# A change to a kernel

A Trainium2 kernel in raw Bass. Each change is traced through the code before it is run; then its result is given, and at the end why.

## The inputs

From the reference program:

~~~python
D_MODEL = 1024
BATCH = 1
SEQ = 1024
DEPTH = 1
DEC_BATCH = 1
DEC_SEQ = 64
PAST_LEN = 2048
CHUNK = 64
Q_BLOCK = 128
A_HEADS = 8
NOPE_DIM = 64
ROPE_DIM = 32
V_DIM = 64
Q_LORA = 384
KV_LORA = 256
ROPE_THETA = 10000.0
SM_SCALE = (NOPE_DIM + ROPE_DIM) ** -0.5
R_HEADS = 8
R_HEAD_DIM = 64
R_WIDTH = R_HEADS * R_HEAD_DIM
DECAY_LORA = 64
AAA_LORA = 64
GATE_LORA = 128
RW_COLS = 3 * R_WIDTH + DECAY_LORA + AAA_LORA + GATE_LORA
MLA_COLS = Q_LORA + KV_LORA + ROPE_DIM
IN_COLS = MLA_COLS + RW_COLS
D_MIX = A_HEADS * V_DIM + R_WIDTH
D_FF = -(-8 * D_MODEL // (3 * 256)) * 256
RMS_EPS = 1e-6
LNX_EPS = 64e-5
kernel_name = 'hybrid_mla_rwkv7_stream_step'
~~~

The reference program's inputs, by name, type and shape:

~~~text
x_prompt: float32 [1, 1024, 1024]
x_sample: float32 [1, 64, 1024]
c_prompt: float32 [1, 1024]
c_sample: float32 [1, 1024]
cache_ckv: float32 [1, 1, 2048, 256]
cache_krope: float32 [1, 1, 2048, 32]
state_wkv: float32 [1, 1, 8, 64, 64]
state_shift: float32 [1, 1, 1792]
ada_w: float32 [1, 1024, 6144]
ada_b: float32 [1, 6144]
norm_g: float32 [1, 4, 1024]
w_in: float32 [1, 1024, 2464]
q_norm_g: float32 [1, 384]
kv_norm_g: float32 [1, 256]
w_uq: float32 [1, 384, 768]
w_uk: float32 [1, 256, 8, 64]
w_uv: float32 [1, 256, 8, 64]
rw_mu: float32 [1, 1792]
rw_w0: float32 [1, 512]
rw_w2: float32 [1, 64, 512]
rw_a0: float32 [1, 512]
rw_a2: float32 [1, 64, 512]
rw_g2: float32 [1, 128, 512]
rw_kk: float32 [1, 512]
rw_ka: float32 [1, 512]
rw_rk: float32 [1, 8, 64]
lnx_g: float32 [1, 512]
lnx_b: float32 [1, 512]
w_out: float32 [1, 1024, 1024]
w_gate: float32 [1, 1024, 2816]
w_up: float32 [1, 1024, 2816]
w_down: float32 [1, 2816, 1024]
~~~

## The kernel

This version passes the check below. Parts that the changes do not touch are left out, as marked.

~~~python
from contextlib import ExitStack, contextmanager
import numpy as np
import concourse.bass as bass
from concourse import mybir
F32 = mybir.dt.float32
F32R = mybir.dt.float32r
ALU = mybir.AluOpType
ACT = mybir.ActivationFunctionType
AX_X = mybir.AxisListType.X
P = 128
D = 1024
KD = D // P
TP = 1024
TS = 64
T = TP + TS
PAST = 2048
C = 64
HEADS = 8
PAIRS = HEADS // 2
DH = 64
ROPE = 32
QL, KVL = 384, 256
KQ, KKV = QL // P, KVL // P
RW = 512
KR = RW // P
# ... lines 26 to 29 left out
TM = T + 1
SAMPLE_COL = TP + 1
KEYS = T + PAST
# ... lines 33 to 37 left out
LEVELS = 6
# ... lines 39 to 43 left out
K_ALL = K_CS + T
# ... lines 45 to 47 left out
K_CHUNKS = CH + [(T + 512 * j, 512) for j in range(PAST // 512)]
V_GROUPS = [[0, 1, 2, 3], [4, 5, 6, 7], [8]] + [list(range(9 + 4 * j, 13 + 4 * j)) for j in range(4)]
PJOBS = 2 * (TP // P)
JOBS = PJOBS + 2
QTILES = JOBS // 2
# ... lines 53 to 69 left out
    tiles = jb // 2 + 1 if jb < PJOBS else 17
# ... lines 71 to 76 left out
EARLY, SLABS = 4, 12
WB = 6
class Steps:
    def __init__(self, eng, sem):
        self.eng, self.sem, self.base, self.n = eng, sem, 0, 0
    def mark(self, ins):
        ins.then_inc(self.sem, 1)
        self.n += 1
    def wait(self):
        self.eng.wait_ge(self.sem, self.base + self.n)
    def done(self, ins):
        self.mark(ins)
        self.wait()
    @contextmanager
    def loop(self, count, per):
        start = self.base + self.n
        count = count if isinstance(count, range) else range(count)
        with self.eng.Fori(count[0], count[-1] + 1) as i:
            self.base, self.n = (i * per + (start - count[0] * per) if per else start), 0
            yield i
            assert self.n == per, f"the body makes {self.n} steps, not {per}"
        self.base, self.n = start + len(count) * per, 0
def build(nc, d):
    with ExitStack() as ctx:
        def sem(name):
            return ctx.enter_context(nc.semaphore(name))
        def place(start, *tensors):
            out = []
            for name, shape, *dt in tensors:
                out.append(nc.alloc_sbuf_tensor_at(name, shape, dt[0] if dt else F32, offset=start))
                start += -(-int(np.prod(shape[1:])) * 4 // 32) * 32
            return *out, start
        (con, vec, mod, gains, cs_c, omm, oma, sh_out, sm, krope, rstd, WA) = place(
            17 * 1024,
            ("con", [P, K_ALL]), ("vec", [P, V_ALL]), ("mod", [P, 48, 2]),
            ("gains", [P, 4, 8, 2]),
            ("cs_c", [P, 8, 2]), ("omm", [P, 14]), ("oma", [P, 4]),
            ("sh_out", [P, 14, 2]), ("sm", [P, 3, 2]),
            ("krope", [P, T]), ("rstd", [P, T]))
        tile = [P, KD, P]
        wraw0, wraw1, whi0, whi1, wlo0, wlo1, R1 = place(
            WA, ("wraw0", tile), ("wraw1", tile), ("whi0", tile, F32R), ("whi1", tile, F32R), ("wlo0", tile, F32R), ("wlo1", tile, F32R))
        wraw, whi, wlo = [wraw0, wraw1], [whi0, whi1], [wlo0, wlo1]
# ... lines 120 to 126 stand in the diff
        assert end <= R2
        cq, ckv, raw0, raw1, mix, end = place(R2, ("cq", [P, KQ, T]), ("ckv", [P, KKV, T]), ("raw0", [P, TM + 1]), ("raw1", [P, TM + 1]),
                                              ("mix", [P, RW_TILES, TM]))
        raw = [raw0, raw1]
        assert end <= END
        RAW_AT = R2 + (KQ + KKV) * T * 4
        MIX_AT = RAW_AT + 2 * (-(-(TM + 1) * 4 // 32) * 32)
        lw, kk, bb, sqr, rn, w2a2, g2, end = place(R1, ("lw", [P, KR, TM]), ("kk", [P, KR, TM]), ("bb", [P, KR, TM]), ("sqr", [P, TM]),
                                                   ("rn", [P, TM]), ("w2a2", [P, RW]), ("g2", [P, RW]))
        assert end <= R2
        sl0, sl1, end = place(WA, ("sq_lat0", sq), ("sq_lat1", sq))
        sq_lat = [sl0, sl1]
        bn0, bn1, go0, go1, tmp, end = place(WA, ("bn0", [P, TM]), ("bn1", [P, TM]), ("go0", [P, TM]), ("go1", [P, TM]), ("tmp", [P, TM]))
        bonus, gout = [bn0, bn1], [go0, go1]
        assert end <= R1
        cum, pinc0, pneg, bk, ar0, vv, gm0, tt0, xt, bktm0, uv, st0, st1, rhs, end = place(
            WA, ("cum", [P, PAIRS, C + 1]), ("pinc0", [P, PAIRS, C + 1]), ("pneg", [P, PAIRS, C]), ("bk", [P, PAIRS, 2 * C]),
            ("ar0", [P, PAIRS, 2 * C]), ("vv", [P, PAIRS, 2, C]), ("gm0", [P, 2, PAIRS, 2 * C]),
            ("tt0", [P, 2, PAIRS, C]),
            ("xt", [P, PAIRS, C]), ("bktm0", [P, PAIRS, P]), ("uv", [P, PAIRS, P]), ("st0", [P, PAIRS, DH]), ("st1", [P, PAIRS, DH]),
            ("rhs", [P, PAIRS, C]))
        state = [st0, st1]
        assert end <= R1
        gm1, end = place(WA - T * 4, ("gm1", [P, 2, PAIRS, 2 * C]))
        assert end <= WA
        nlev, tt1, end = place(RAW_AT, ("nlev", [P, LEVELS, PAIRS, C]), ("tt1", [P, 2, PAIRS, C]))
        assert end <= MIX_AT
        past, kt0, kt1, qt0, qt1, vt, aw, pinc1, end = place(
            R1, ("past", [P, KKV, PAST]), ("kt0", [P, KEYS]), ("kt1", [P, KEYS]), ("qt0", [P, T]), ("qt1", [P, T]), ("vt", [P, 25, P]), ("aw", [P, 1280]),
            ("pinc1", [P, PAIRS, C + 1]))
        kt, qt = [kt0, kt1], [qt0, qt1]
        assert end <= R2
        ci0, ci1, yb0, yb1, vz0, vz1, ar1, bktm1, pr0, pr1, pt0, pt1, rt0, rt1, end = place(
            MIX_AT, ("ci0", [P, SF, PAIRS, C]), ("ci1", [P, SF, PAIRS, C]), ("yb0", [P, PAIRS, C]), ("yb1", [P, PAIRS, C]),
            ("vz0", [P, PAIRS, P]), ("vz1", [P, PAIRS, P]), ("ar1", [P, PAIRS, 2 * C]), ("bktm1", [P, PAIRS, P]),
            ("pr0", [P, TS + PAST]), ("pr1", [P, TS + PAST]), ("pt0", [P, 1088]), ("pt1", [P, 1088]), ("rt0", [P, 364]), ("rt1", [P, 364]))
        pinc, ar, gm, tt, bktm, vz = [pinc0, pinc1], [ar0, ar1], [gm0, gm1], [tt0, tt1], [bktm0, bktm1], [vz0, vz1]
        cin, ybuf, probs, pt, rtmp = [ci0, ci1], [yb0, yb1], [pr0, pr1], [pt0, pt1], [rt0, rt1]
        OATT_AT = (END - PAIRS * T * 4) // 32 * 32
        assert end <= OATT_AT
        oatt, _ = place(OATT_AT, ("oatt", [P, PAIRS, T]))
        yt, _ = place(R2, ("yt", [P, KR, T]))
        bon, gat, end = place(MIX_AT, ("bon", [P, KR, T]), ("gat", [P, KR, T]))
# ... lines 170 to 176 stand in the diff
        sq2 = [s0, s1]
        assert end <= END
        acc, ahi, alo, draw, dhi0, dhi1, dlo0, dlo1, sil0, sil1, sil2, end = place(
            R2, ("acc", [P, KD, T]), ("ahi", [P, 4, T], F32R), ("alo", [P, 4, T], F32R), ("draw", [P, D]),
            ("dhi0", [P, D], F32R), ("dhi1", [P, D], F32R), ("dlo0", [P, D], F32R), ("dlo1", [P, D], F32R),
            ("sil0", [P, 364]), ("sil1", [P, 364]), ("sil2", [P, 364]))
        dhi, dlo, sil = [dhi0, dhi1], [dlo0, dlo1], [sil0, sil1, sil2]
        assert end <= END
        x3, _ = place(R1, ("x3", [P, KD, T]))
        s0, s1, _ = place(R2 + KD * T * 4, ("sq3_0", sq), ("sq3_1", sq))
        sq3 = [s0, s1]
        ps = ctx.enter_context(nc.psum_tensor("ps", [P, 8, 512], F32))
        ident = con[:, K_IDENT:K_IDENT + P]
        ones = con[:, K_ONES:K_ONES + P]
        block64 = con[:, K_BLOCK:K_BLOCK + P]
        gmask = con[:, K_GMASK:K_GMASK + P]
        eye2 = con[:, K_EYE2:K_EYE2 + C]
        eps_rms = con[:, K_EPS:K_EPS + 1]
        eps_ln = con[:, K_EPS + 1:K_EPS + 2]
        zero = con[:, K_EPS + 2:K_EPS + 3]
        cs = con[:, K_CS:K_CS + T]
        const_in, vec_in = sem("const_in"), sem("vec_in")
# ... lines 199 to 205 stand in the diff
        w_in_sem = [sem(f"w_loaded{u}") for u in range(2)]
        w_hi, w_lo = sem("w_hi"), sem("w_lo")
        out_ready = [sem(f"out_ready{u}") for u in range(2)]
        bank_free = [sem(f"bank_free{u}") for u in range(2)]
        sq_ready, sq_used = sem("sq_ready"), sem("sq_used")
        root_ready, rstd_ready = sem("root_ready"), sem("rstd_ready")
        xn_ready, affine_done, hi_ready, lo_ready = sem("xn_ready"), sem("affine_done"), sem("hi_ready"), sem("lo_ready")
        v_step, s_step, g_step = sem("vector_step"), sem("scalar_step"), sem("pool_step")
        raw_zero, raw_ready, mix_done = sem("raw_zero"), sem("raw_ready"), sem("mix_done")
        shift_sent = sem("shift_sent")
        lora_in, lora_act, lora_mm, lora_ev = sem("lora_in"), sem("lora_act"), sem("lora_mm"), sem("lora_evicted")
        kk_raw, kk_sq, kk_mm, kk_root, pre_done = sem("kk_raw"), sem("kk_sq"), sem("kk_mm"), sem("kk_root"), sem("pre_done")
        state_in, state_ready = sem("state_in"), sem("state_ready")
        scan_out, bg_out = sem("scan_out"), sem("bg_out")
        bonus_sent, gate_sent = [sem(f"bonus_sent{u}") for u in range(2)], [sem(f"gate_sent{u}") for u in range(2)]
        bonus_raw, bonus_mm, bonus_done = sem("bonus_raw"), sem("bonus_mm"), sem("bonus_done")
        gate_mm, gate_ev = sem("gate_mm"), sem("gate_evicted")
        cin_in = [sem(f"cin_in{u}") for u in range(2)]
        y_sent = [sem(f"y_sent{u}") for u in range(2)]
        y_back, bg_back = sem("y_back"), sem("bg_back")
        c_cum, c_exp_a, c_exp, c_ab, c_k, c_v = sem("c_cum"), sem("c_exp_a"), sem("c_exp"), sem("c_ab"), sem("c_k"), sem("c_v")
        c_gmm, c_tr, c_gm, c_tm, c_lev = sem("c_gmm"), sem("c_tr"), sem("c_gm"), sem("c_tm"), sem("c_lev")
        c_xmm, c_xev, c_tmm, c_tev = sem("c_xmm"), sem("c_xev"), sem("c_tmm"), sem("c_tev")
        c_rmm, c_rev, c_umm, c_uev, c_ymm, c_yev, c_smm, c_sev = (sem(n) for n in (
            "c_rmm", "c_rev", "c_umm", "c_uev", "c_ymm", "c_yev", "c_smm", "c_sev"))
        c_uvv = sem("c_uvv")
        state_out = sem("state_out")
        mean_mm, yc_done, ysq_done, var_mm, y_root, y_norm, y_affine = (sem(n) for n in (
            "mean_mm", "yc_done", "ysq_done", "var_mm", "y_root", "y_norm", "y_affine"))
        rw_done = sem("rw_done")
        qkv_norm = sem("qkv_norm")
        past_in, aw_in = sem("past_in"), sem("aw_in")
        krope_put = sem("krope_put")
        ka_ev, kd_ev, kp_mm = sem("k_even_evicted"), sem("k_odd_evicted"), sem("k_mm")
        qp_mm, qa_ev, qd_ev = sem("q_mm"), sem("q_nope_evicted"), sem("q_rope_evicted")
        vp_mm, v_ev = sem("v_mm"), sem("v_evicted")
        s_mm, nmax, p_exp, p_norm = sem("scores_ready"), sem("negmax_ready"), sem("exp_ready"), sem("probs_ready")
        t_mm, t_ev, o_mm, o_ev = sem("probs_t_ready"), sem("probs_t_evicted"), sem("out_heads_ready"), sem("out_evicted")
        osplit_hi, osplit_lo = sem("osplit_hi"), sem("osplit_lo")
# ... lines 245 to 255 left out
        FF_M = OUT_M + KD // 2
# ... lines 257 to 261 left out
        def o_parts(h):
            return [(h[:, 0:KR, :], oatt[:, :, :]), (h[:, KR:KD, :], yt[:, :, :])]
# ... lines 264 to 267 left out
        def split_hi(act, m, u, first=False):
# ... lines 269 to 271 left out
            nc.scalar.copy(whi[u][:, :, :], wraw[u][:, :, :]).then_inc(w_hi, 1)
# ... lines 273 to 275 left out
        def project(pe, m, u, first=False, tokens=None):
            pe.wait_ge(w_lo, 2 * m + u + 1)
            for c, (a, n) in enumerate(CH):
# ... lines 279 to 283 left out
                for k in range(KD):
                    for w, x in ((whi, hhi), (whi, hlo), (wlo, hhi)):
                        mm = nc.tensor.matmul(out, w[u][:, k, :], x[:, k, a:a + n],
                                              start=(k == 0 and w is whi and x is hhi), stop=(k == KD - 1 and w is wlo))
                mm.then_inc(out_ready[u], 1)
        NORMS = {"n1": (KD, D), "q": (KQ, QL), "kv": (KKV, KVL), "m": (KD, D), "n2": (KD, D), "f": (KD, D)}
# ... lines 290 to 354 left out
        def _(sp):
            for u in range(2):
                sp.sem_inc(y_sent[u], 16)
            sp.dma_start(con[:, :], d["table"]).then_inc(const_in, 16)
            sp.dma_start(vec[:, :], d["vectors"]).then_inc(vec_in, 16)
            ada = d["ada_w"].rearrange("(k p) n -> p k n", p=P)
            for c in range(EARLY):
                if c < 3:
                    a, n = CH[c]
                    sp.dma_start(x1[:, :, a:a + n], d["x_t"].rearrange("(k p) t -> p k t", p=P)[:, :, a:a + n]).then_inc(x_in[c], 16)
# ... lines 365 to 379 left out
            def spill(field, j, row):
                sp.dma_start(d["scan"][0:CHUNKS, :, field, j, :].rearrange("c p t -> p c t"),
                             row[:, 0:TP].rearrange("p (c t) -> p c t", t=C)).then_inc(scan_out, 16)
                sp.dma_start(d["scan"][CHUNKS, :, field, j, :], row[:, SAMPLE_COL:TM]).then_inc(scan_out, 16)
            def spill_row(name, j, row, signal):
                sp.dma_start(d[name][j, :, 0:TP], row[:, 0:TP]).then_inc(signal, 16)
                sp.dma_start(d[name][j, :, TP:T], row[:, SAMPLE_COL:TM]).then_inc(signal, 16)
# ... lines 387 to 418 left out
            for e in range(2):
                sp.dma_start(kt[e][64:96, T:KEYS], d["krope_t"]).then_inc(past_in, 16)
# ... lines 421 to 445 left out
            sp.wait_ge(o_ev, QTILES * PAIRS + 1)
            load_slab = lambda n: sp.dma_start(late[n % 2][:, :, :], ada[:, :, 512 * n:512 * n + 512]).then_inc(late_in[n % 2], 16)
            load_slab(EARLY)
# ... lines 449 to 453 left out
            load_slab(EARLY + 1)
# ... lines 455 to 459 left out
            for n in range(EARLY + 2, SLABS):
                sp.wait_ge(slab_mm, n - 1)
                load_slab(n)
            sp.wait_ge(osplit_lo, 2)
            for c, (a, n) in enumerate(CH):
                sp.dma_start(x2[:, :, a:a + n], d["x_t"].rearrange("(k p) t -> p k t", p=P)[:, :, a:a + n]).then_inc(x2_in, 16)
            with sp.Fori(OUT_M + 1, FF_M) as m:
                for u in range(2):
                    load_weight(sp, m, u)
            for u in range(2):
                load_weight(sp, FF_M, u)
            for c, (a, n) in enumerate(CH):
                sp.wait_ge(x2_done, c + 1)
                sp.dma_start(d["x_mid"].rearrange("(k p) t -> p k t", p=P)[:, :, a:a + n], x2[:, :, a:a + n]).then_inc(x2_out, 16)
            sp.wait_ge(sq_used, first_piece["n2"] + 6)
            def load_down(g, u, first=False):
                if not first:
                    sp.wait_ge(d_lo, 2 * g + u)
                sp.dma_start(draw[:, :], d["w_down"][bass.ds((2 * g + u) * P, P), :]).then_inc(d_in, 16)
            load_weight(sp, FF_M + 1, 0)
            load_weight(sp, FF_M + 1, 1)
            load_down(0, 0, first=True)
            with sp.Fori(1, GROUPS) as g:
                for j in range(2):
                    for u in range(2):
                        load_weight(sp, 2 * g + FF_M + j, u)
                load_down(g - 1, 1)
                load_down(g, 0)
            load_down(GROUPS - 1, 1)
            for u in range(2):
                sp.wait_ge(out_ready[u], 3 * (FF_M + 2 * GROUPS))
            sp.wait_ge(x2_out, 48)
            sp.dma_start(x3[:, :, :], d["x_mid"].rearrange("(k p) t -> p k t", p=P)).then_inc(x3_in, 16)
            for c, (a, n) in enumerate(CH):
                sp.wait_ge(y_done, c + 1)
                sp.dma_start(d["y"].rearrange("(k p) t -> p k t", p=P)[:, :, a:a + n], x3[:, :, a:a + n]).then_inc(stored, 16)
            sp.wait_ge(stored, 16 * 6)
            sp.wait_ge(state_out, 32)
        @block.gpsimd
# ... lines 499 to 504 stand in the diff
            pool.wait_ge(scan_out, 16 * 2 * SF * KR)
            for u in range(2):
                pool.wait_ge(bonus_sent[u], 64)
                pool.wait_ge(gate_sent[u], 64)
            nc.gpsimd.memset(state[0][:, :, :], 0.0).then_inc(state_ready, 1)
            for u in range(2):
                nc.gpsimd.memset(vz[u][:, :, :], 0.0).then_inc(state_ready, 1)
            nc.gpsimd.memset(cum[:, :, 0:1], 0.0).then_inc(state_ready, 1)
            def prepare(f, u):
                pool.wait_ge(cin_in[u], 8 * f + 16 - 8 * u)
                pool.wait_ge(c_exp, f + 1 + 1)
                pool.wait_ge(c_tr, f + 1)
                for e in range(2):
                    r = slice(64 * e, 64 * e + 64)
                    k_half = bk[r, :, C * (1 - e):C * (1 - e) + C]
                    nc.gpsimd.tensor_tensor(k_half, cin[u][r, 4, :, :], pneg[r, :, :], ALU.mult).then_inc(c_k, 1)
            def slot_pool(s, u):
                if not isinstance(s, int) or s <= CHUNKS:
                    pool.wait_ge(c_gm, 2 * s + 2 + 1)
                    pool.wait_ge(c_xmm, LEVELS * s + 1)
                    for l in range(LEVELS):
                        for e in range(2):
                            r = slice(64 * e, 64 * e + 64)
                            lv = con[r, K_LEVEL + C * l:K_LEVEL + C * l + C].unsqueeze(1).broadcast_to([64, PAIRS, C])
                            nc.gpsimd.tensor_tensor(nlev[r, l, :, :], gm[u][r, e, :, 0:C], lv, ALU.mult).then_inc(c_lev, 1)
                if not isinstance(s, int) or s >= 1:
                    pool.wait_ge(c_tm, s + 1)
                    pool.wait_ge(c_ymm, s)
                    pool.sem_inc(pool_waited, 1)
                    nc.gpsimd.tensor_copy(uv[0:64, :, 64:128], vz[1 - u][0:64, :, 64:128]).then_inc(c_uvv, 1)
                    nc.gpsimd.tensor_copy(uv[64:128, :, 0:64], vz[1 - u][64:128, :, 0:64]).then_inc(c_uvv, 1)
                if not isinstance(s, int) or s < CHUNKS:
                    prepare(s + 1, 1 - u)
            prepare(0, 0)
            slot_pool(0, 0)
            with pool.Fori(0, CHUNKS // 2 - 1) as s2:
                for x in (1, 2):
# ... lines 542 to 547 stand in the diff
        @block.scalar
        def _(act):
            step = Steps(act, s_step)
            start_at_one(act, c_exp, c_tm, c_yev)
            act.wait_ge(vec_in, 16)
            nc.scalar.activation(cs_c[:, :, :].rearrange("p a b -> p (a b)"), vec[:, V_C:V_C + 16], ACT.Silu).then_inc(silu_c, 1)
            act.wait_ge(const_in, 16)
            def put_row(n, row, bank):
# ... lines 556 to 562 stand in the diff
                    ins = nc.scalar.activation(mod[:, 4 * n + j, :], ps[:, bank, 8 * (n % 4) + 2 * j:8 * (n % 4) + 2 * j + 2], ACT.Identity,
                                               bias=vec[:, V_ADAB + 4 * n + j:V_ADAB + 4 * n + j + 1])
                    if j < 3:
                        step.mark(ins)
                ins.then_inc(mod_done, 1)
            for c in range(3):
                act.wait_ge(x_in[c], 16)
                norm_squares(act, "n1", x1, sq1, c)
                norm_root(act, "n1", c)
                if c:
                    put_row(c - 1, mrow, 0)
            modulation(0, 2)
            for n in range(2, EARLY):
                put_row(n, mrow, 0)
                modulation(n - 1, 2)
            modulation(EARLY - 1, 2)
            def affine_split(src, c, gain, shift, count):
                act.wait_ge(xn_ready, count + 1)
                a, n = CH[c]
                for k in range(KD):
                    for b, w, s in segments(c):
                        step.mark(nc.scalar.activation(src[:, k, b:b + w], src[:, k, b:b + w], ACT.Identity,
                                                       bias=mod[:, shift + k, s:s + 1], scale=gains[:, gain, k, s:s + 1]))
                step.wait()
                nc.scalar.copy(hhi[:, :, a:a + n], src[:, :, a:a + n]).then_inc(hi_ready, 1)
            act.wait_ge(gains_done, 1)
            act.wait_ge(mod_done, EARLY)
            for c in range(3):
                affine_split(x1, c, 0, 0, c)
            def put_chunks(u, m, place):
                for c in range(3):
                    act.wait_ge(out_ready[u], 3 * m + c + 1)
                    parts = place(c)
                    for j, (dst, a, n) in enumerate(parts):
                        ins = nc.scalar.copy(dst, ps[:, 3 * u + c, a:a + n])
                        if j == len(parts) - 1:
                            ins.then_inc(bank_free[u], 1)
                        else:
                            step.mark(ins)
# ... lines 602 to 604 left out
            act.wait_ge(mod_done, EARLY)
# ... lines 606 to 614 left out
            def raw_place(u):
                def place(c):
                    a, n = CH[c]
                    if c < 2:
                        return [(raw[u][:, 1 + a:1 + a + n], 0, n)]
                    return [(raw[u][:, 1 + a:1 + TP], 0, TP - a), (raw[u][:, TM + 1 - TS:TM + 1], TP - a, TS)]
                return place
            def raw_rows(m, j, u, first=False):
                if not first:
                    act.wait_ge(mix_done, j - 1)
                step.mark(nc.scalar.copy(raw[u][:, TP + 1:TP + 2], vec[:, bass.ds(j + V_SHIFT, 1)]))
# ... lines 626 to 628 left out
                step.mark(nc.scalar.copy(sh_out[:, bass.ds(j, 1), :].rearrange("p a b -> p (a b)"), raw[u][:, TP:TM + 1:TM - TP]))
# ... lines 630 to 656 left out
            for j in range(KR):
                for c in range(3):
# ... lines 659 to 662 left out
                    nc.scalar.copy(gout[j % 2][:, CM * c:CM * c + CM], ps[:, 6 + q % 2, 0:CM]).then_inc(gate_ev, 1)
# ... lines 664 to 674 left out
            for e in range(2):
                nc.scalar.copy(kt[e][64:96, 0:T], krope[64:96, :]).then_inc(krope_copied, 1)
            def prepare_scalar(f, u):
# ... lines 678 to 684 left out
                nc.scalar.copy(vv[:, :, :, :], cin[u][:, 5, :, :].unsqueeze(2).broadcast_to([P, PAIRS, 2, C])).then_inc(c_v, 1)
            def level_copy(j, l):
                act.wait_ge(c_xmm, LEVELS * j + l + 1 + 1)
                act.wait_ge(c_tmm, (LEVELS - 1) * j + l)
                nc.scalar.copy(xt[:, :, :].rearrange("p a b -> p (a b)"), ps[:, WB, 0:PAIRS * C]).then_inc(c_xev, 1)
# ... lines 690 to 692 left out
            def put_u(i):
# ... lines 694 to 696 left out
                step.mark(nc.scalar.copy(uv[0:64, :, 0:64], u3[0:64, :, :]))
                nc.scalar.copy(uv[64:128, :, 64:128], u3[64:128, :, :]).then_inc(c_uev, 1)
            def put_y(i, u):
# ... lines 700 to 702 left out
                nc.scalar.copy(ybuf[u][:, :, :].rearrange("p a b -> p (a b)"), ps[:, WB + 1, PAIRS * C:2 * PAIRS * C]).then_inc(c_yev, 1)
            def slot_scalar(s, u):
# ... lines 705 to 717 left out
                step.mark(nc.scalar.copy(bktm[u][:, :, :].rearrange("p a b -> p (a b)"), ps[:, WB, :]))
                v3 = ps[:, WB + 1, :].rearrange("p (a b) -> p a b", a=PAIRS)
                step.mark(nc.scalar.copy(vz[u][0:64, :, 64:128], v3[0:64, :, 64:128]))
                nc.scalar.copy(vz[u][64:128, :, 0:64], v3[64:128, :, 0:64]).then_inc(c_tm, 1)
# ... lines 722 to 744 left out
            def attend_scalar(hp):
                for l, (dst, n) in enumerate(K_CHUNKS):
                    act.wait_ge(kp_mm, 7 * hp + l + 1)
                    nc.scalar.copy(kt[0][0:64, dst:dst + n], ps[0:64, l % 4, 0:n]).then_inc(ka_ev, 1)
# ... lines 749 to 755 left out
                for g, tiles in enumerate(V_GROUPS):
                    act.wait_ge(vp_mm, 7 * hp + g + 1)
                    rows = TS if tiles == [8] else P
                    nc.scalar.copy(vt[0:rows, tiles[0]:tiles[-1] + 1, :],
# ... lines 760 to 767 left out
            def exponentials(jb, hp):
# ... lines 769 to 771 left out
                if jb < PJOBS:
                    n = P * (jb // 2 + 1)
                    dst, src, r = probs[u][:, 0:n], ps[:, 2 * u:2 * u + 2, :].rearrange("p a b -> p (a b)")[:, 0:n], slice(0, P)
                else:
                    dst, src, r = probs[u][0:TS, :].rearrange("p (a b) -> p a b", a=6), ps[0:TS, 0:6, 0:352], slice(0, TS)
                nc.scalar.activation(dst, src, ACT.Exp, bias=sm[r, 0, u:u + 1], accum_out=sm[r, 1, u:u + 1]).then_inc(p_exp, 1)
            def put_probs(jb, g, hp):
# ... lines 779 to 783 left out
                if jb >= PJOBS and g == 0:
                    step.mark(nc.scalar.copy(pt[u][0:TS, 0:w], ps[0:TS, 4, 0:w]))
                    nc.scalar.copy(pt[u][:, w:t1 * w], ps[:, 4, w:t1 * w]).then_inc(t_ev, 1)
                else:
                    nc.scalar.copy(pt[u][:, t0 * w:t1 * w], ps[:, 4, 0:(t1 - t0) * w]).then_inc(t_ev, 1)
# ... lines 789 to 798 left out
            for j in range(KR):
                if j < 2:
                    y_squares(j)
                put_row(EARLY + j, late_row, 4)
                if j:
                    modulation(EARLY + j - 1, 6)
            for j in range(KR):
                act.wait_ge(var_mm, j + 1)
                for c, (a, n) in enumerate(CH):
                    ins = nc.scalar.activation(yn[:, j, a:a + n], ps[:, 3 + c, 0:n], ACT.Sqrt, bias=eps_ln, scale=1.0 / DH)
                    if c < 2:
                        step.mark(ins)
                ins.then_inc(y_root, 1)
                if j + 2 < KR:
                    y_squares(j + 2)
                put_row(EARLY + KR + j, late_row, 0)
                modulation(EARLY + KR + j - 1, 6)
# ... lines 816 to 822 left out
            act.wait_ge(o_ev, QTILES * PAIRS + 1)
            act.wait_ge(rw_done, KR)
            act.wait_ge(mod_done, SLABS)
            for dst, src in o_parts(hhi):
                nc.scalar.copy(dst, src).then_inc(osplit_hi, 1)
            act.wait_ge(osplit_lo, 2)
            for n in range(KD):
# ... lines 830 to 843 left out
            def down_hi(g, u):
                act.wait_ge(d_in, 16 * (2 * g + u + 1))
                act.wait_ge(down_ready, 24 * g + 1)
                nc.scalar.copy(dhi[u][:, :], draw[:, :]).then_inc(d_hi, 1)
            def gate(g, slot, j, first=False, last=False):
# ... lines 849 to 859 left out
                for c, (a, n) in enumerate(CH):
                    act.wait_ge(prod_ready, q + c + 1)
                    nc.scalar.copy(ahi[:, slot + j, a:a + n], sil[c][:, 0:n]).then_inc(act_hi, 1)
# ... lines 863 to 884 left out
        def _(dve):
            step = Steps(dve, v_step)
            start_at_one(dve, c_gm, c_sev, o_ev, qd_ev, d_added)
            dve.wait_ge(vec_in, 16)
            dve.wait_ge(const_in, 16)
            step.mark(nc.vector.tensor_scalar(omm[:, :], vec[:, V_MU:V_MU + 14], -1.0, 1.0, ALU.mult, ALU.add))
            step.mark(nc.vector.tensor_scalar(oma[:, :], vec[:, V_KA:V_KA + 4], -1.0, 1.0, ALU.mult, ALU.add))
            def times_rstd(dst, src, c):
                a, n = CH[c]
                nc.vector.tensor_tensor(dst[:, :, a:a + n], src[:, :, a:a + n], over_tiles(rstd[:, a:a + n], KD), ALU.mult).then_inc(xn_ready, 1)
# ... lines 895 to 898 left out
            for c in range(3):
                norm_recip(dve, "n1", c)
                dve.wait_ge(x_in[c], 16)
                times_rstd(x1, x1, c)
            def gain(which, at0, plus, last=False):
                g = vec[:, V_NORM + 8 * which:V_NORM + 8 * which + 8].unsqueeze(2).broadcast_to([P, 8, 2])
                ins = nc.vector.scalar_tensor_tensor(out=gains[:, which, :, :], in0=mod[:, at0:at0 + 8, :], scalar=plus, in1=g,
                                                     op0=ALU.add, op1=ALU.mult)
                ins.then_inc(gains_done, 1)
            dve.wait_ge(mod_done, EARLY)
# ... lines 909 to 911 left out
            for c in range(3):
                rest(x1, c, c)
            for n in range(MLA_TILES):
                m, u = n // 2, n % 2
                split_lo(dve, m + 1, u)
                if n == MLA_TILES - 1:
                    dve.wait_ge(bank_free[u], 3 * m + 3)
                    step.mark(nc.vector.tensor_tensor(krope[64:96, :], mix[64:96, 12, 0:T], cs[64:96, :], ALU.mult))
                    step.done(nc.vector.tensor_tensor(mix[64:96, 13, 0:T], mix[96:128, 12, 0:T], cs[96:128, :], ALU.mult))
                    nc.vector.tensor_tensor(krope[64:96, :], krope[64:96, :], mix[64:96, 13, 0:T], ALU.add).then_inc(krope_put, 1)
# ... lines 922 to 937 left out
            for name, src, k, v0 in (("q", cq, KQ, V_QG), ("kv", ckv, KKV, V_KVG)):
                for c, (a, n) in enumerate(CH):
                    norm_recip(dve, name, c)
                    dve.wait_ge(sq_used, first_piece[name] + c + 1)
                    for t in range(k):
                        ins = nc.vector.scalar_tensor_tensor(out=src[:, t, a:a + n], in0=src[:, t, a:a + n], scalar=vec[:, v0 + t:v0 + t + 1],
                                                             in1=rstd[:, a:a + n], op0=ALU.mult, op1=ALU.mult)
                        if t < k - 1:
                            step.mark(ins)
                        else:
                            ins.then_inc(qkv_norm, 1)
# ... lines 949 to 971 left out
            def prepare_sums(f, u):
                dve.wait_ge(cin_in[u], 8 * f + 16 - 8 * u)
                dve.wait_ge(c_exp, f + 1)
                for p in range(PAIRS):
                    ins = nc.vector.tensor_tensor_scan(cum[:, p, 1:C + 1], ones[:, 0:C], cin[u][:, 0, p, :], 0.0, ALU.mult, ALU.add)
                    if p < PAIRS - 1:
                        step.mark(ins)
                    else:
                        ins.then_inc(c_cum, 1)
            def prepare_rows(f, u):
# ... lines 982 to 985 left out
                step.mark(nc.vector.tensor_tensor(a[:, :, 0:C], x[:, 1, :, :], pinc[u][:, :, 0:C], ALU.mult))
                step.mark(nc.vector.tensor_tensor(a[:, :, C:2 * C], x[:, 3, :, :], pinc[u][:, :, 1:C + 1], ALU.mult))
                step.mark(nc.vector.tensor_tensor(bk[0:64, :, 0:C], x[0:64, 2, :, :], pneg[0:64, :, :], ALU.mult))
# ... lines 989 to 996 left out
            def invert_first(j, u):
# ... lines 998 to 1000 left out
                step.mark(nc.vector.tensor_tensor(tt[u][:, 0, :, :], nlev[:, 0, :, :], eye4, ALU.add))
# ... lines 1002 to 1062 left out
            def job_norm(jb, hp):
                u = jb % 2
                r = slice(0, P if jb < PJOBS else TS)
# ... lines 1066 to 1069 left out
            def put_out(i, hp):
                a, w = (P * i, P) if i < QTILES - 1 else (TP, TS)
                dve.wait_ge(o_mm, JOBS * hp + 2 * i + 2 + 1)
                nc.vector.tensor_copy(oatt[:, bass.ds(hp, 1), a:a + w].rearrange("p a b -> p (a b)"), ps[:, 5, 0:w]).then_inc(o_ev, 1)
            def attend_vector(hp):
# ... lines 1075 to 1078 left out
                for e in range(2):
                    for c, (a, n) in enumerate(CH):
# ... lines 1081 to 1083 left out
                        step.mark(nc.vector.scalar_tensor_tensor(out=rtmp[0][64:96, 0:n], in0=ps[64:96, 4 + l % 2, 0:n], scalar=SCALE,
# ... lines 1085 to 1114 left out
            for j in range(KR):
                for c, (a, n) in enumerate(CH):
                    dve.wait_ge(mean_mm, 3 * j + c + 1)
                    ins = nc.vector.scalar_tensor_tensor(out=yt[:, j, a:a + n], in0=ps[:, c, 0:n], scalar=-1.0 / DH, in1=yt[:, j, a:a + n],
                                                         op0=ALU.mult, op1=ALU.add)
                    if c < 2:
                        step.mark(ins)
                ins.then_inc(yc_done, 1)
# ... lines 1123 to 1138 left out
            dve.wait_ge(o_ev, QTILES * PAIRS + 1)
# ... lines 1140 to 1146 left out
            for n in range(KD):
                split_lo(dve, OUT_M + 1 + n // 2, n % 2)
            def residual(dst, src, which, c, signal):
                parts = [(k, b, w, s) for k in range(KD) for b, w, s in segments(c)]
                for i, (k, b, w, s) in enumerate(parts):
                    ins = nc.vector.scalar_tensor_tensor(out=dst[:, k, b:b + w], in0=src[:, k, b:b + w], scalar=gains[:, which, k, s:s + 1],
                                                         in1=dst[:, k, b:b + w], op0=ALU.mult, op1=ALU.add)
                    if i < len(parts) - 1:
                        step.mark(ins)
                    else:
                        ins.then_inc(signal, 1)
            dve.wait_ge(x2_in, 48)
            for c, (a, n) in enumerate(CH):
                norm_recip(dve, "m", c)
                step.done(nc.vector.tensor_tensor(m1[:, :, a:a + n], m1[:, :, a:a + n], over_tiles(rstd[:, a:a + n], KD), ALU.mult))
# ... lines 1162 to 1187 left out
            def add_down(g):
                for x in range(24):
                    k, (a, n) = x // 3, CH[x % 3]
                    dve.wait_ge(down_ready, 24 * g + x + 1 + 1)
                    nc.vector.tensor_tensor(acc[:, k, a:a + n], acc[:, k, a:a + n], ps[:, 6 + x % 2, 0:n], ALU.add).then_inc(d_added, 1)
            def group(g, slot, last=False):
                product(g, slot, 0)
                down_lo(g - 1, 0)
                down_lo(g - 1, 1)
                product(g, slot, 1, last=last)
                dve.wait_ge(d_added, 24 * (g - 1) + 1)
                add_down(g - 1)
            dve.wait_ge(acc_zero, 1)
            product(0, 0, 0)
            product(0, 0, 1)
            with dve.Fori(0, (GROUPS - 3) // 2) as it:
                group(2 * it + 1, 2)
                group(2 * it + 2, 0)
            group(GROUPS - 2, 2)
            group(GROUPS - 1, 0, last=True)
            down_lo(GROUPS - 1, 0)
            down_lo(GROUPS - 1, 1)
            dve.wait_ge(d_added, 24 * (GROUPS - 1) + 1)
            add_down(GROUPS - 1)
            dve.wait_ge(d_added, 24 * GROUPS + 1)
            dve.wait_ge(x3_in, 16)
            for c, (a, n) in enumerate(CH):
                norm_recip(dve, "f", c)
                dve.wait_ge(sq_used, first_piece["f"] + 2 * c + 2)
                step.done(nc.vector.tensor_tensor(acc[:, :, a:a + n], acc[:, :, a:a + n], over_tiles(rstd[:, a:a + n], KD), ALU.mult))
                residual(x3, acc, 3, c, y_done)
        @block.tensor
        def _(pe):
            def before_small():
                pe.sem_inc(waited, 1)
            start_at_one(pe, c_tr, c_xmm, c_ymm, c_smm, c_tmm, c_umm, t_mm, o_mm, down_ready)
            pe.wait_ge(const_in, 16)
            def ada(n, source, filled, bank):
                pe.wait_ge(filled, 16 * ((n - EARLY) // 2 + 1 if n >= EARLY else 1))
# ... lines 1227 to 1242 stand in the diff
                    norm_sum(pe, "n1", sq1, n)
                ada(n, slab[n], slab_in[n], 0)
                if n:
                    turn_row(n - 1, mrow, 2)
            turn_row(EARLY - 1, mrow, 2)
            pe.wait_ge(mod_done, EARLY)
            project(pe, 0, 0, first=True, tokens=0)
            project(pe, 0, 1, first=True)
            with pe.Fori(1, OUT_M) as m:
                for u in range(2):
                    project(pe, m, u)
            for u in range(2):
                pe.wait_ge(bank_free[u], 3 * OUT_M)
            for name in ("q", "kv"):
                for c in range(3):
                    norm_sum(pe, name, sq_lat, c)
            pe.wait_ge(lora_act, 2)
            pe.wait_ge(mix_done, RW_TILES)
            pe.wait_ge(lora_in, 32)
            for j in range(KR):
                for s in range(2):
                    if j:
                        pe.wait_ge(lora_ev, 2 * j + s - 1)
                    for c in range(3):
                        mm = nc.tensor.matmul(ps[:, 3 * s + c, 0:CM], w2a2[64 * s:64 * s + 64, P * j:P * j + P],
                                              mix[64 * s:64 * s + 64, 12, CM * c:CM * c + CM], start=True, stop=True)
                    mm.then_inc(lora_mm, 1)
            pe.wait_ge(root_ready, chunk_no["kv"] + 3)
            for q in range(3 * KR):
                j, c = q // 3, q % 3
                if q >= 2:
                    pe.wait_ge(gate_ev, q - 1)
                nc.tensor.matmul(ps[:, 6 + q % 2, 0:CM], g2[:, P * j:P * j + P], mix[:, 13, CM * c:CM * c + CM], start=True, stop=True).then_inc(gate_mm, 1)
            def block_sum(src, b, signal):
                for c in range(3):
                    mm = nc.tensor.matmul(ps[:, b + c, 0:CM], block64, src[:, CM * c:CM * c + CM], start=True, stop=True)
                mm.then_inc(signal, 1)
            pe.wait_ge(lora_ev, 2 * KR)
# ... lines 1281 to 1292 left out
            def per_head():
                return [(p, e, slice(64 * e, 64 * e + 64)) for p in range(PAIRS) for e in range(2)]
            def products(j, u):
# ... lines 1296 to 1301 left out
                for e in range(2):
                    r = slice(64 * e, 64 * e + 64)
# ... lines 1304 to 1306 left out
            def turns(j, u):
                pe.wait_ge(c_v, j + 1)
                pe.wait_ge(c_gm, 2 * j + 2 + 1)
                for p in range(PAIRS):
                    nc.tensor.transpose(ps[:, WB, P * p:P * p + P], bk[:, p, :], ident)
                for p in range(PAIRS):
                    mm = nc.tensor.transpose(ps[:, WB + 1, P * p:P * p + P], vv[:, p, :, :].rearrange("p a b -> p (a b)"), ident)
                mm.then_inc(c_tr, 1)
            def level_x(j, u, l):
# ... lines 1316 to 1321 left out
                for p, e, r in per_head():
                    x = tt[u][r, 1, p, :] if l else con[r, K_EYE2:K_EYE2 + C]
# ... lines 1324 to 1395 left out
            def scores(jb, hp):
                e, u, i = jb % 2, jb % 2, jb // 2
                if jb >= PJOBS:
                    pe.wait_ge(p_exp, JOBS * hp + jb)
                    pe.wait_ge(t_ev, T_GROUPS * hp + T_FIRST[jb])
                    pe.wait_ge(o_ev, QTILES * hp + QTILES - 1 + 1)
                    for b in range(6):
                        mm = nc.tensor.matmul(ps[0:TS, b, 0:352], qt[e][0:96, TP:T], kt[e][0:96, TP + 352 * b:TP + 352 * b + 352], start=True, stop=True)
# ... lines 1404 to 1411 left out
            def turn(jb, g, hp):
# ... lines 1413 to 1420 left out
                for t in range(t0, t1):
                    if jb < PJOBS:
                        mm = nc.tensor.transpose(ps[:, 4, P * (t - t0):P * (t - t0) + P], probs[u][:, P * t:P * t + P], ident)
                    else:
                        k0, rows = (0, TS) if t == 0 else (TS + P * (t - 1), P)
                        mm = nc.tensor.transpose(ps[0:rows, 4, TS * (t - t0):TS * (t - t0) + TS], probs[u][0:TS, k0:k0 + rows], con[0:TS, 0:TS])
                mm.then_inc(t_mm, 1)
            def values(jb, hp):
                e, u, i = jb % 2, jb % 2, jb // 2
                pe.wait_ge(t_ev, T_GROUPS * hp + T_FIRST[jb + 1])
                if i >= 1:
                    pe.wait_ge(o_ev, QTILES * hp + i + 1)
                r = slice(64 * e, 64 * e + 64)
                if jb == PJOBS:
                    pe.wait_ge(p_exp, JOBS * hp + JOBS)
                if jb >= PJOBS:
                    before_small()
                    for t in range(17):
                        rows = slice(0, TS if t == 0 else P)
# ... lines 1440 to 1444 left out
            def attend_tensor(hp):
                pe.wait_ge(aw_in, 16 * hp + 16)
                pe.wait_ge(o_ev, QTILES * hp + 1)
# ... lines 1448 to 1450 left out
                for l, (dst, n) in enumerate(K_CHUNKS):
# ... lines 1452 to 1454 left out
                    for k in range(KKV):
                        src = ckv[:, k, dst:dst + n] if l < 3 else past[:, k, dst - T:dst - T + n]
# ... lines 1457 to 1501 left out
            pe.wait_ge(o_ev, QTILES * PAIRS + 1)
            pe.wait_ge(c_yev, CHUNKS + 1 + 1)
            for j in range(KR):
# ... lines 1505 to 1508 left out
                n = EARLY + j
                ada(n, late[n % 2], late_in[n % 2], 4)
                if j:
                    turn_row(n - 1, late_row, 6)
            pe.wait_ge(mrow_ready, EARLY + KR)
            pe.wait_ge(yc_done, KR)
            for j in range(KR):
# ... lines 1516 to 1521 left out
                n = EARLY + KR + j
                ada(n, late[n % 2], late_in[n % 2], 0)
                turn_row(n - 1, late_row, 6)
            turn_row(SLABS - 1, late_row, 6)
# ... lines 1526 to 1555 left out
            def products(m, u, c):
                a, n = CH[c]
                for k in range(KD):
                    for w, x in ((whi, hhi), (whi, hlo), (wlo, hhi)):
                        mm = nc.tensor.matmul(ps[:, 3 * u + c, 0:n], w[u][:, k, :], x[:, k, a:a + n],
                                              start=(k == 0 and w is whi and x is hhi), stop=(k == KD - 1 and w is wlo))
# ... lines 1562 to 1603 left out
def kernel(**inputs):
# ... lines 1605 to 1607 left out
    def columns(v):
        return np.reshape(v, (-1, P)).T
    def tiles(w):
        return np.reshape(w, (KD, P, -1, P)).transpose(2, 1, 0, 3).reshape(-1, P, KD * P)
# ... lines 1612 to 1619 left out
    gate_up = np.stack([gate, up], axis=1).reshape(-1, P, KD * P)
# ... lines 1621 to 1625 left out
    c2 = np.stack([x["c_prompt"][0].reshape(KD, P), x["c_sample"][0].reshape(KD, P)]).transpose(2, 1, 0).reshape(P, 2 * KD)
    vectors = np.concatenate([columns(x[n][0]) for n in ("norm_g", "q_norm_g", "kv_norm_g", "rw_mu", "rw_w0", "rw_a0", "rw_kk", "rw_ka",
                                                       "rw_rk", "lnx_g", "lnx_b", "ada_b")] + [c2, columns(x["state_shift"][0, 0])], axis=1)
    arrays = {
        "table": shape_table(),
        "vectors": vectors,
        "x_t": np.concatenate([x["x_prompt"][0], x["x_sample"][0]]).T,
# ... lines 1633 to 1638 left out
        "ckv_t": x["cache_ckv"][0, 0].T,
        "krope_t": x["cache_krope"][0, 0].T,
        "state0": x["state_wkv"][0, 0].reshape(PAIRS, 2, DH, DH).transpose(1, 3, 0, 2).reshape(P, PAIRS * DH),
    }
    outs = {"y": (D, T), "ckv_out": (KVL, T), "krope_out": (ROPE, T), "wkv": (2, P, PAIRS * DH), "shift": (P, 2 * RW_TILES)}
# ... lines 1644 to 1650 left out
    for name, shape in {"scan": (CHUNKS + 1, P, SF, PAIRS, C), "y_chunks": (CHUNKS + 1, P, PAIRS * C),
                        "bonus_rows": (KR, P, T), "gate_rows": (KR, P, T)}.items():
        d[name] = nc.dram_tensor(name, shape, F32, kind="Internal").ap()
    d["x_mid"] = nc.dram_tensor("x_mid", (D, T), F32, kind="Internal").ap()
    build(nc, d)
    got = run_bass_kernel_spmd(nc, [feed], core_ids=[0]).results[0]
    y, ckv, krope = (got[f"out_{n}"].T for n in ("y", "ckv_out", "krope_out"))
# ... lines 1658 to 1662 left out
~~~

## The check

Each version is built for the chip and then run in the instruction-level simulator with its race detector on. The run must end, and the outputs must be finite and agree with the reference within bounds. A version can fail by a data race, a semaphore race, a deadlock, NaN or inf, wrong values, a read of memory that it has not written, or a refusal by the build. The simulator fills memory that was never written with NaN and refuses most reads of bytes that still belong to an earlier tile.

## Change 1, to the kernel above

~~~diff
--- before.py
+++ after.py
@@ -120,7 +120,7 @@
         hhi, hlo, R2 = place(R1, ("hhi", [P, KD, T], F32R), ("hlo", [P, KD, T], F32R))
         END = nc.sbuf_usable_end
         sq = [P, 4, 364]
-        x1, s0, s1, r0, r1, end = place(R2, ("x1", [P, KD, T]), ("sq1_0", sq), ("sq1_1", sq), ("mrow0", [2, 512]), ("mrow1", [2, 512]))
+        x1, s0, s1, r0, r1, end = place(R2, ("x1", [P, KD, T]), ("sq1_0", sq), ("sq1_1", sq), ("mrow0", [P, P]), ("mrow1", [P, P]))
         sq1, mrow = [s0, s1], [r0, r1]
         assert end <= END
         *slab, end = place(R1, *((f"slab{u}", [P, KD, 512]) for u in range(EARLY)))
@@ -170,7 +170,7 @@
         assert end <= OATT_AT
         yn, ysq0, ysq1, LATE_AT = place(R1, ("yn", [P, KR, T]), ("ysq0", [P, T]), ("ysq1", [P, T]))
         ysq = [ysq0, ysq1]
-        l0, l1, r0, r1, end = place(LATE_AT, ("late0", [P, KD, 512]), ("late1", [P, KD, 512]), ("mrow2", [2, 512]), ("mrow3", [2, 512]))
+        l0, l1, r0, r1, end = place(LATE_AT, ("late0", [P, KD, 512]), ("late1", [P, KD, 512]), ("mrow2", [P, P]), ("mrow3", [P, P]))
         late, late_row = [l0, l1], [r0, r1]
         assert end <= R2
         m1, x2, s0, s1, end = place(R2, ("m1", [P, KD, T]), ("x2", [P, KD, T]), ("sq2_0", sq), ("sq2_1", sq))
@@ -199,7 +199,7 @@
         x_in = [sem(f"x_in{c}") for c in range(3)]
         slab_in = [sem(f"slab_in{u}") for u in range(EARLY)]
         late_in = [sem(f"late_in{u}") for u in range(2)]
-        mrow_ready, turned = sem("mrow_ready"), sem("turned")
+        mrow_zero, mrow_ready, turned = sem("mrow_zero"), sem("mrow_ready"), sem("turned")
         silu_c, waited, pool_waited = sem("silu_c"), sem("waited"), sem("pool_waited")
         slab_mm, mod_done = sem("slab_mm"), sem("mod_done")
         gains_done = sem("gains_done")
@@ -499,6 +499,8 @@
         def _(pool):
             step = Steps(pool, g_step)
             start_at_one(pool, c_k, c_lev)
+            for u in range(2):
+                nc.gpsimd.memset(mrow[u][:, :], 0.0).then_inc(mrow_zero, 1)
             pool.wait_ge(lo_ready, 3)
             for u in range(2):
                 nc.gpsimd.memset(raw[u][:, 0:1], 0.0).then_inc(raw_zero, 1)
@@ -542,6 +544,9 @@
                     slot_pool(2 * s2 + x, x % 2)
             for x in range(CHUNKS - 1, SLOTS):
                 slot_pool(x, x % 2)
+            pool.wait_ge(o_ev, QTILES * PAIRS + 1)
+            for u in range(2):
+                nc.gpsimd.memset(late_row[u][:, :], 0.0).then_inc(mrow_zero, 1)
             pool.wait_ge(hi_ready, 6)
             pool.wait_ge(lo_ready, 6)
             nc.gpsimd.memset(acc[:, :, :], 0.0).then_inc(acc_zero, 1)
@@ -556,7 +561,13 @@
                 act.wait_ge(slab_mm, n + 1)
                 if n % EARLY >= 2:
                     act.wait_ge(turned, n - 1)
-                nc.scalar.copy(row[n % 2][:, :], ps[0:2, bank + n % 2, :]).then_inc(mrow_ready, 1)
+                act.wait_ge(mrow_zero, 2 if n < EARLY else 4)
+                for j in range(4):
+                    ins = nc.scalar.copy(row[n % 2][32 * j:32 * j + 2, :], ps[32 * j:32 * j + 2, bank + n % 2, 0:P])
+                    if j < 3:
+                        step.mark(ins)
+                    else:
+                        ins.then_inc(mrow_ready, 1)
             def modulation(n, bank):
                 act.wait_ge(turned, n + 1)
                 for j in range(4):
@@ -1227,16 +1238,16 @@
                 if n % EARLY >= 2:
                     pe.wait_ge(mrow_ready, n - 1)
                 for k in range(KD):
-                    mm = nc.tensor.matmul(ps[0:2, bank + n % 2, :], cs_c[:, k, :], source[:, k, :], start=(k == 0), stop=(k == KD - 1))
+                    for j in range(4):
+                        mm = nc.tensor.matmul(ps[32 * j:32 * j + 2, bank + n % 2, 0:P], cs_c[:, k, :], source[:, k, P * j:P * j + P],
+                                              start=(k == 0), stop=(k == KD - 1))
                 mm.then_inc(slab_mm, 1)
             def turn_row(n, row, bank):
                 pe.wait_ge(mrow_ready, n + 1)
                 if n:
                     pe.wait_ge(mod_done, n)
-                for j in range(4):
-                    mm = nc.tensor.matmul(ps[:, bank, 8 * (n % 4) + 2 * j:8 * (n % 4) + 2 * j + 2], row[n % 2][:, P * j:P * j + P], con[0:2, 0:2],
-                                          start=True, stop=True)
-                mm.then_inc(turned, 1)
+                nc.tensor.matmul(ps[:, bank, 8 * (n % 4):8 * (n % 4) + 8], row[n % 2][:, :], ident.rearrange("p (j c) -> p j c", c=32)[:, :, 0:2],
+                                 start=True, stop=True).then_inc(turned, 1)
             pe.wait_ge(silu_c, 1)
             for n in range(EARLY):
                 if n < 3:
~~~

### Trace

1. The hunks, in order.
 - `mrow0/1`: `[2, 512]` to `[P, P]`, so 2048 B to 512 B per partition, but on 128 partitions.
 - `mrow2/3` (`late_row`): the same change, after `late0/1`.
 - A new semaphore `mrow_zero`.
 - Pool start: two memsets of `mrow`, each incrementing `mrow_zero`.
 - Pool after the slots: a wait on `o_ev`, then two memsets of `late_row`.
 - `put_row`: a wait on `mrow_zero` (2 or 4), then four ScalarE copies of `[2, 128]` at partitions 0, 32, 64, 96. The last one increments `mrow_ready`.
 - `ada`: each k issues four matmuls, into partitions 32j..32j+1, columns 0..127 of `bank + n % 2`.
 - `turn_row`: one matmul, K=128, M=128, N=8, with a strided view of `ident` as moving operand.

2. Layout. Both pairs shrink by 3072 B per partition in total, so neither `assert end` can newly fail. Early rows start at R2 + 34816 + 2·5824 = R2 + 46464 and end at R2 + 47488. They sit past `x1` and `sq1`, and the slabs live in R1. Late rows start at R1 + 17408 + 8704 + 32768 = R1 + 58880 and end at R1 + 59904.

3. Who else uses the early bytes, now that all partitions are touched? `mix` starts at R2 + 21760 + 8768 = R2 + 30528, with 4356 B per tile, so its fourth tile covers them. Projection starts on PE after `pe.wait_ge(mod_done, EARLY)`, and `mod_done` 4 follows `turned` 4. All reads of `mrow` are then over, and the memsets came before those through `mrow_zero` and `mrow_ready`. Mix rows come from projection results, so the reuse is ordered.

4. Who held the late bytes? In the attention layout, `past` takes 16384, `kt` 25088 and `qt` 8704, so `vt` runs from R1 + 50176 to R1 + 62976 and covers the late rows. Could the Pool memset hit a live `vt`? It waits `o_ev >= QTILES * PAIRS + 1` = 9·4+1 = 37. `o_ev` starts at one and `put_out` adds 36. The last `put_out` (hp 3, i = 8) waits `o_mm` at 18·3+16+2+1 = 73, after every `values` job. The ScalarE writes of `vt` precede the PE reads. The memset is therefore after the last use. SP's late slab DMAs wait on the same value and write bytes below R1 + 58880.

5. The next tenant of the late bytes is `hlo` (R1 + 34816 to R1 + 69632). ScalarE waits `mod_done, SLABS` before `osplit_hi`. That covers `turned` 12, so all row reads are over. The DVE lines that write `hlo` are partly left out, but what they must be ordered after has not moved in time; only the row's partitions grew.

6. Can the new waits close a cycle? Early: the Pool memsets stand before `lo_ready` and depend on nothing shown except `start_at_one`. Late: Pool reaches its wait after its last slot. `o_ev` 37 comes from attention and needs no later Pool work; `acc_zero` is consumed far later. ScalarE's `put_row(4)` waits for `mrow_zero` 4, and Pool's memsets need nothing from that phase. No cycle. Thresholds are 2 and 4, all increments come from Pool in order, and increments 3 and 4 follow attention, long after the early waits. No other increment can satisfy them.

7. PSUM groups in `ada`. Four groups are open at once in one bank, which is a suspicion: does `start` of j = 1 clear j = 0's bits? The Trainium skill (PSUM page) says the zero region is the bank times the 32-partition quadrants written, and that groups in different quadrants are independent. The outputs start at 0, 32, 64, 96 with M = 2, one quadrant each. At k = 0 each clears its own; k = 1..7 accumulate. Columns 0..127 are 512 B, inside the bank.

8. Completion. `slab_mm` is on the last matmul, k = 7, j = 3. The Trainium skill (TensorE page) says matmuls complete in program order, column tiles included, so quadrants 0..2 are complete too. All four share one row tile (K = 128 from partition 0), so the row-tile collision rule does not apply. Column tile 96: the same page lists 0/32/64/96 as output starts. Its remark on an unsupported quadrant 3 concerns the `xbus_sel` table, a field moved off matmul on trn2. Whether the builder itself refuses 96 is not visible.

9. Copies. `ps[32j:32j+2, bank + n % 2, 0:P]` is written before it is read, and output and input start on the same partition. The first three are step-marked and the fourth signals `mrow_ready`. ScalarE is strict FIFO, so could the signal overtake earlier copies? `put_chunks` and `modulation` hand over with the same form, and the later copy's completion follows the earlier ones in the engine pipeline. The calls sit in Python loops, outside any `Steps.loop`, so no per-trip count assertion changes; later `step.wait()` counts the marks through `self.n`.

10. Row and bank reuse.
 - n = 2: ScalarE waits `turned` 1; PE's `ada` waits `mrow_ready` 1 before rewriting bank 0.
 - n = 4: fresh `late_row[0]`, bank 4, after `o_ev`.
 - n = 8: no `turned` wait by the condition, but `modulation(6, 6)` already waited `turned` 7, covering the read of `late_row[0]` for n = 6.
 - n = 9: `modulation(7, 6)` waited `turned` 8.
 - n = 11: waits `turned` 10.
 PE waits `mrow_ready, EARLY + KR` before banks 3..5 take variances, and `yc_done, KR` before banks 0..2 take `ada`. New quadrants of these banks are under the same guards.

11. Values of `turn_row`. Row partition 32j+c, column m holds modulation value 128j+m of stream c; all other partitions hold zero from the memset. `ident` reshaped as `(j c)` with c = 32, cut at 0:2, selects columns 32j and 32j+1. Output column 2j+c at partition m is row[32j+c, m]. `modulation` reads `8 * (n % 4) + 2 * j` for two columns: the same mapping as before. Partitions outside the eight copied ones contribute 0·0, never NaN, thanks to `mrow_zero`. `start=True` clears bits only, and the columns of earlier n keep data already consumed under `mod_done`.

12. Operand form. The moving operand is `[P, 4, 2]` and the output `[P, 8]`: both give eight elements per partition, and steps 32 and 1 fit an access pattern. The printed matmuls do not show this pair of ranks; the hardware takes element streams. Stationary is 128 by 128 fp32, legal. Memset on Pool targets SBUF only.

13. Weighing. No fault follows from the printed lines. The riskiest new access is the Pool memset of `late_row` over `vt`, closed by `pool.wait_ge(o_ev, QTILES * PAIRS + 1)`; next are the interleaved groups, closed by separate quadrants. What remains is a builder refusal over output partition 96 or the rank mismatch. The forecast is that the version passes.

Verdict before the run: it passes the check (chance of passing: 77 in 100).

### Result

The version passed the check. It also gave the right result on a Trainium2 chip.

## Why change 1 passed

A near version failed with a data race:

~~~text
PsumBankConflict: PSUM bank conflict (core 0): PE WRITE(ps) and the earlier PE WRITE(ps) both use PSUM bank 2, partitions 0-31, and nothing orders them: the earlier instruction is PE instruction #81 and engine PE is only synchronized with PE instructions through #48. PSUM collision: two Tensor Engine matmuls from different row tiles (stationary operands at SBUF partitions 0 and 32, tiling mode 32x128) write the same PSUM bank quadrant (partitions 0-127 and 0-127) without ordering. The PE array runs different row tiles of one tiling mode concurrently; on trn2 this is NRT error 1004 (PSUM_COLLISION) at 4 or more fp32 columns per matmul and silently wrong sums at 1-2 columns.
[cut]
~~~

From that version to this one:

~~~diff
--- before.py
+++ after.py
@@ -200,5 +200,5 @@
         slab_in = [sem(f"slab_in{u}") for u in range(EARLY)]
         late_in = [sem(f"late_in{u}") for u in range(2)]
-        mrow_ready, turned = sem("mrow_ready"), sem("turned")
+        mrow_zero, mrow_ready, turned = sem("mrow_zero"), sem("mrow_ready"), sem("turned")
         silu_c, waited, pool_waited = sem("silu_c"), sem("waited"), sem("pool_waited")
         slab_mm, mod_done = sem("slab_mm"), sem("mod_done")
@@ -500,4 +500,6 @@
             step = Steps(pool, g_step)
             start_at_one(pool, c_k, c_lev)
+            for u in range(2):
+                nc.gpsimd.memset(mrow[u][:, :], 0.0).then_inc(mrow_zero, 1)
             pool.wait_ge(lo_ready, 3)
             for u in range(2):
@@ -543,4 +545,7 @@
             for x in range(CHUNKS - 1, SLOTS):
                 slot_pool(x, x % 2)
+            pool.wait_ge(o_ev, QTILES * PAIRS + 1)
+            for u in range(2):
+                nc.gpsimd.memset(late_row[u][:, :], 0.0).then_inc(mrow_zero, 1)
             pool.wait_ge(hi_ready, 6)
             pool.wait_ge(lo_ready, 6)
@@ -557,4 +562,5 @@
                 if n % EARLY >= 2:
                     act.wait_ge(turned, n - 1)
+                act.wait_ge(mrow_zero, 2 if n < EARLY else 4)
                 for j in range(4):
                     ins = nc.scalar.copy(row[n % 2][32 * j:32 * j + 2, :], ps[32 * j:32 * j + 2, bank + n % 2, 0:P])
@@ -1241,9 +1247,6 @@
                 if n:
                     pe.wait_ge(mod_done, n)
-                for j in range(4):
-                    q = slice(32 * j, 32 * j + 2)
-                    mm = nc.tensor.matmul(ps[:, bank, 8 * (n % 4) + 2 * j:8 * (n % 4) + 2 * j + 2], row[n % 2][q, :], con[q, q],
-                                          start=True, stop=True)
-                mm.then_inc(turned, 1)
+                nc.tensor.matmul(ps[:, bank, 8 * (n % 4):8 * (n % 4) + 8], row[n % 2][:, :], ident.rearrange("p (j c) -> p j c", c=32)[:, :, 0:2],
+                                 start=True, stop=True).then_inc(turned, 1)
             pe.wait_ge(silu_c, 1)
             for n in range(EARLY):
~~~

The easiest place to break was `turn_row`, which must gather four pieces lying at row partitions 0, 32, 64 and 96.

The near version used four matmuls with stationary `row[n % 2][q, :]`, `q = slice(32 * j, 32 * j + 2)`. All wrote columns of one bank on partitions 0-127. Its message names two PE writes to bank 2 with stationary operands at partitions 0 and 32. Those are likely the j = 0 and j = 1 matmuls of the first `turn_row` call. The message states the deciding rule, and the Trainium skill's PSUM page agrees: different row tiles of one tiling mode may not write one bank and quadrant unordered.

Here one matmul takes `row[n % 2][:, :]`, K = 128 from partition 0, so there is no second row tile. The strided `ident` view picks columns 32j and 32j+1, which keeps the mapping `modulation` reads. In the kernel before the change all four matmuls started at row partition 0.

Full K reads 120 partitions that no copy fills. The Pool memsets and `act.wait_ge(mrow_zero, 2 if n < EARLY else 4)` make them zero before the row is signalled. Without them the matmul would read parts of the row that nothing has written; not run.

In `ada` the four outputs occupy separate quadrants from one row tile, so neither row-tile collision nor a cleared neighbour group arises.

The trace in hindsight. The forecast was right. Steps 7, 8 and 11 decided it: separate quadrants, one row tile in `ada`, zeroed rows with the right column selection. The row-tile rule was applied in step 8 to `ada` only, never to `turn_row`, where the near version failed.

Step 10 is false in "before banks 0..2 take `ada`": `bank + n % 2` with bank 0 gives banks 0 and 1.

Step 5 rested on left-out DVE lines. Step 9 closed the copies' completion order partly on `put_chunks` and `modulation` having the same form.

The result settles that the build accepts output partition 96 and the `[P, 4, 2]` operand against an eight-column output. The chip run gave the right result with both.

To carry over. When matmuls are re-sliced onto other partitions, check the stationary operand's start partition: different row tiles of one tiling mode must not write one PSUM bank and quadrant unordered. If one full-K matmul replaces them, check that every unfilled row is zeroed first.
